# Transformer layer with forgetting attention, gated recurrence, feed-forward and layer norms

A Trainium2 kernel in Tile, and a series of changes to it. Each change is traced through the code, then its result is given.

The kernel first records every engine call in a `Plan`, which derives each call's predecessors from overlapping boxes and counts the calls on each tile. `schedule` then simulates five queues and the slots of each tag, and `issue` emits the calls sorted by their planned start, while Tile supplies the semaphores. In most projections the operands are split into float32r high and low parts, and `mm3` forms each product there with three PE matmuls into PSUM banks. Eight attention heads and four recurrent heads write `ya_d` and `yb_d`; these are gated, merged, normalised, passed through a feed-forward in three groups and normalised again. Most tags have between one and six buffers, so a tile waits until every call on an earlier holder of its slot has finished.

## The inputs

The reference program's inputs, by name, type and shape:

~~~text
x: float32 [1, 1024, 1024]
w_in: float32 [1, 1024, 5640]
b_fgate: float32 [1, 8]
hgrn_lb_logits: float32 [1, 512]
hgrn_norm_g: float32 [1, 128]
w_branch_a: float32 [1, 512, 1024]
w_branch_b: float32 [1, 512, 1024]
w_out: float32 [1, 1024, 1024]
ln1_g: float32 [1, 1024]
ln1_b: float32 [1, 1024]
w_ff_in: float32 [1, 1024, 5632]
w_ff_out: float32 [1, 2816, 1024]
ln2_g: float32 [1, 1024]
ln2_b: float32 [1, 1024]
~~~

## The kernel

This version passes the check below.

~~~python
import math
from contextlib import ExitStack
import numpy as np
import concourse.bass as bass
from concourse import mybir
from concourse._compat import with_exitstack
F32 = mybir.dt.float32
F32R = mybir.dt.float32r
BF16 = mybir.dt.bfloat16
U16 = mybir.dt.uint16
AF = mybir.ActivationFunctionType
ALU = mybir.AluOpType
PSUM = bass.MemoryType.PSUM
DRAM = bass.MemoryType.DRAM
P = 128
S = 1024
D = 1024
KC = D // P
NT = S // P
HA, DH = 8, 64
HB = 4
NB = 512
FF = 2816
NCH = FF // P
GROUPS = (8, 8, 6)
LATE = (11, 13, 15)
POOL_SCALE = True
POOL_BIAS = True
SLACK = 100.0
SWITCH = 300.0
ALPHA = 2.0 ** 0.25
LN_EPS = 1e-5
RMS_EPS = 1e-6
LEVELS = (64, 32, 16, 8, 4, 2, 1)
BIG = 1e30
class Queue:
    def __init__(self, plan, engine, name):
        self.plan, self.engine, self.name = plan, engine, name
    def __getattr__(self, method):
        return lambda *args, **kw: self.plan.add(self, method, args, kw)
class Plan:
    LAT = {"PE": 197.0, "ACT": 131.0, "DVE": 128.0, "POOL": 66.0, "SP": 1950.0}
    OWN = {"PE": 0.0, "ACT": 0.0, "DVE": 127.0, "POOL": 60.0, "SP": 1950.0}
    SETS = {AF.Exp: 0, AF.Ln: 0, AF.Sigmoid: 1, AF.Silu: 2}
    def __init__(self, tc):
        self.tc = tc
        self.calls, self.tiles, self.log, self.first = [], {}, {}, {}
        self.queues = {}
    def queue(self, name, engine):
        q = self.queues[name] = Queue(self, engine, name)
        return q
    def tile(self, pool, shape, dt, tag, name, bufs):
        t = pool.tile(shape, dt, tag=tag, name=name, bufs=bufs)
        self.tiles[t.tensor.name] = [tag, bufs, 0, 0.0]
        return t
    @staticmethod
    def box(ap):
        t = ap.tensor
        dims = ap.ap
        if str(ap.space).endswith(bass.MemoryType.DRAM):
            lo = ap.offset
            return t.name, (0, 1, lo, lo + 1 + sum(s * (n - 1) for s, n in dims))
        if str(ap.space).endswith(bass.MemoryType.PSUM):
            return t.name, (0, P, 0, 1 << 30)
        step = max(dims[0][0], 1)
        p0, lo = divmod(ap.offset, step)
        return t.name, (p0, p0 + dims[0][1], lo, lo + 1 + sum(s * (n - 1) for s, n in dims[1:]))
    def add(self, q, method, args, kw):
        outs, ins = [], []
        flat = list(args) + [v for k, v in kw.items() if k != "accum_out"]
        for i, v in enumerate(flat):
            if isinstance(v, bass.AP):
                (outs if i == 0 else ins).append(v)
        if "accum_out" in kw:
            outs.append(kw["accum_out"])
        if method == "copy_predicated":
            ins.append(outs[0])
        n = len(self.calls)
        pred = set()
        names = set()
        for writes, aps in ((False, ins), (True, outs)):
            for ap in aps:
                name, b = self.box(ap)
                names.add(name)
                seen = self.log.setdefault(name, [])
                keep = []
                for e in seen:
                    m, w, c = e
                    hit = c[0] < b[1] and b[0] < c[1] and c[2] < b[3] and b[2] < c[3]
                    if hit and (w or writes) and m != n:
                        pred.add(m)
                    if not (writes and m != n and b[0] <= c[0] and c[1] <= b[1] and b[2] <= c[2] and c[3] <= b[3]):
                        keep.append(e)
                keep.append((n, writes, b))
                self.log[name] = keep
        fresh = sorted(x for x in names if x in self.tiles)
        for name in fresh:
            self.tiles[name][2] += 1
            self.first.setdefault(name, n)
        self.calls.append((q, method, args, kw, pred, names, fresh, self.cost(q.name, method, outs, ins, kw)))
    def cost(self, eng, method, outs, ins, kw):
        o = outs[0]
        n = o.free_size()
        psum = any(str(a.space).endswith(bass.MemoryType.PSUM) for a in ins)
        if eng == "PE":
            dt = ins[0].dtype
            if method == "transpose":
                return 109.0
            if dt == F32:
                return 2 * max(112.0, n / 1.2 + 2)
            return max(n / 2.4 + 2.5, 60.0 if n <= 128 else 0)
        if eng == "ACT":
            d = n / 1.2 + (52 if psum else 94)
            if "accum_out" in kw:
                d += 93
            return d + 93 * sum(isinstance(kw.get(x), bass.AP) for x in ("scale", "bias"))
        if eng == "DVE":
            scal = sum(1 for a in ins if a.free_size() == 1 and n > 1)
            two = method in ("tensor_scalar", "tensor_copy") and not psum
            if method == "reciprocal":
                return 75.0
            if method == "bn_stats":
                n = ins[0].free_size()
            return n * (0.5208 if two else 1.0417) + 69 + 61 * min(scal, 2)
        if eng == "POOL":
            if method == "tensor_tensor" and kw.get("op") == ALU.pow:
                return 300 + 165 * n
            if method == "tensor_scalar":
                return n * 0.833 + 244
            return n * 2.35
        return o.partition_size() * n * 4 / 358.0 if False else float(o.nbytes()) / 358.0
    def kind(self, call):
        return next((self.SETS.get(x) for x in call[2] if isinstance(x, AF)), None)
    def schedule(self, slack, wait):
        calls = self.calls
        users = [[] for _ in calls]
        left = []
        for i, c in enumerate(calls):
            left.append(len(c[4]))
            for m in c[4]:
                users[m].append(i)
        ready = [0.0] * len(calls)
        avail = {q: [] for q in self.queues}
        free = {q: 600.0 for q in self.queues}
        dma_free = 0.0
        fifo, slots = {}, {}
        for name, i in sorted(self.first.items(), key=lambda kv: kv[1]):
            tag, bufs = self.tiles[name][:2]
            fifo.setdefault(tag, []).append(name)
            slots.setdefault(tag, [0.0] * bufs)
        head = dict.fromkeys(fifo, 0)
        for tag in fifo:
            fifo[tag].reverse()
        held = set()
        table = None
        order = {q: [] for q in self.queues}
        for i, c in enumerate(calls):
            if not left[i]:
                avail[c[0].name].append(i)
        done = 0
        self.times = [0.0] * len(calls)
        while done < len(calls):
            best = None
            for q, av in avail.items():
                for i in av:
                    t = max(free[q], ready[i])
                    ok = True
                    need = {}
                    for name in calls[i][6]:
                        if name in held:
                            continue
                        tag = self.tiles[name][0]
                        k = need.get(tag, 0)
                        if len(fifo[tag]) <= k or fifo[tag][-1 - k] != name:
                            ok = False
                            break
                        if len(slots[tag]) <= k:
                            ok = False
                            break
                        t = max(t, sorted(slots[tag])[k] + 60)
                        need[tag] = k + 1
                    if not ok:
                        continue
                    if q == "ACT":
                        kind = self.kind(calls[i])
                        if kind is not None and kind != table:
                            t += wait
                    if best is None or (t, i) < best[:2]:
                        best = (t, i, q)
            if best is None:
                raise RuntimeError("no call can be placed")
            t, i, q = best
            c = calls[i]
            avail[q].remove(i)
            d = c[7]
            if q == "SP":
                start = max(t + 100, dma_free)
                dma_free = start + d
                free[q] = t + 60
                fin = dma_free
            else:
                if q == "ACT":
                    kind = self.kind(c)
                    if kind is not None and kind != table:
                        table = kind
                        t -= wait
                        d += 1283
                fin = t + d
                free[q] = fin
            self.times[i] = t
            order[q].append((t, i))
            for name in c[6]:
                if name in held:
                    continue
                held.add(name)
                tag = self.tiles[name][0]
                fifo[tag].pop()
                s = slots[tag]
                s.remove(min(s))
            for name in c[5]:
                rec = self.tiles.get(name)
                if rec:
                    rec[2] -= 1
                    rec[3] = max(rec[3], fin + self.LAT[q])
                    if rec[2] == 0:
                        slots[rec[0]].append(rec[3])
            for u in users[i]:
                uq = calls[u][0].name
                lat = self.OWN[q] if uq == q else self.LAT[q]
                if uq == "PE" and q != "PE":
                    lat += slack
                elif uq == "POOL" and q != "POOL":
                    lat += 27
                ready[u] = max(ready[u], fin + lat)
                left[u] -= 1
                if not left[u]:
                    avail[uq].append(u)
            done += 1
        self.end = max(free.values())
        return sorted((t, i) for v in order.values() for t, i in v)
    def issue(self, slack, wait):
        order = self.schedule(slack, wait)
        table = None
        with self.tc.manual_schedule():
            for _, i in order:
                q, method, args, kw = self.calls[i][:4]
                kind = self.kind(self.calls[i]) if q.name == "ACT" else None
                if kind is not None and kind != table:
                    table = kind
                    if kind == 0:
                        q.engine.preload_act_table_set("natural_log_exp_and_others")
                getattr(q.engine, method)(*args, **kw)
@with_exitstack
def trunk(ctx: ExitStack, tc, a: dict, out: bass.AP):
    nc = tc.nc
    plan = Plan(tc)
    sync, act, dve, pool, pe = (plan.queue(n, e) for n, e in (
        ("SP", nc.sync), ("ACT", nc.scalar), ("DVE", nc.vector), ("POOL", nc.gpsimd), ("PE", nc.tensor)))
    cst = ctx.enter_context(tc.tile_pool(name="cst", bufs=1))
    root = ctx.enter_context(tc.tile_pool(name="root", bufs=1))
    ps = ctx.enter_context(tc.tile_pool(name="ps", bufs=1, space=PSUM))
    dram = ctx.enter_context(tc.tile_pool(name="dram", bufs=1, space=DRAM))
    BUFS = {"x": 4, "v": 1, "m": 1, "qk": 6, "kb": 4, "pf": 4, "hl": 2, "ph": 4, "tt": 4, "gt": 2,
            "wr0": 1, "wr1": 1, "wh0": 1, "wh1": 1, "wl0": 1, "wl1": 1}
    BANKS = {"s": 3, "pt": 2, "pv": 1, "g": 1, "h": 1}
    ALL = ("g", "h", "s", "s", "s", "pt", "pt", "pv")
    def bank(tag, name):
        return plan.tile(ps, [P, NB], F32, "ps_" + tag, name, BANKS[tag])
    def take(tag, shape, name, dt=F32):
        return plan.tile(root, [P] + shape, dt, tag, name, BUFS[tag])
    def full(tag, name, dt=F32):
        return take(tag, [S], name, dt)
    def half(tag, name, dt=F32):
        return take(tag, [NB], name, dt)
    def small(shape, name, bufs=4):
        return plan.tile(cst, shape, F32, "c_" + name, name, bufs)
    def keep(shape, name, dt=F32):
        return plan.tile(cst, shape, dt, "k_" + name, name, 1)
    def const(name, shape, dt=F32):
        t = keep(shape, name, dt)
        sync.dma_start(t, a[name])
        return t
    mm, tr = pe.matmul, pe.transpose
    def hs(i):
        return slice(i * NB, (i + 1) * NB)
    def blk(i):
        return slice(i * P, (i + 1) * P)
    def f(ap):
        return ap.bitcast(F32)
    def split(hi, lo, src):
        act.copy(hi, src)
        dve.tensor_sub(lo, src, f(hi))
    turn = [0]
    def lane_of(lane):
        if lane is None:
            lane = turn[0]
            turn[0] ^= 1
        return lane
    def raw_load(src, shape, name, lane=None):
        raw = take(f"wr{lane_of(lane)}", shape, name + "_r")
        sync.dma_start(raw, src)
        return raw
    def weights(src, shape, name, lane=None, raw=None):
        lane = lane_of(lane)
        if raw is None:
            raw = raw_load(src, shape, name, lane)
        hi = take(f"wh{lane}", shape, name + "_h", F32R)
        lo = take(f"wl{lane}", shape, name + "_l", F32R)
        split(hi, lo, raw)
        return hi, lo
    def mm3(o, lh, ll, rh, rl, first, last):
        mm(o, lh, rh, start=first, stop=False)
        mm(o, lh, rl, start=False, stop=False)
        mm(o, ll, rh, start=False, stop=last)
    xh = [take("x", [4, S], f"xh{i}", F32R) for i in range(2)]
    xl = [take("x", [4, S], f"xl{i}", F32R) for i in range(2)]
    def X(c):
        return xh[c // 4][:, c % 4, :], xl[c // 4][:, c % 4, :]
    def project(o, w, hf, kcs=KC, src=None):
        wh, wl = w
        for c in range(kcs):
            rh, rl = (src or X)(c)
            mm3(o, wh[:, c, :], wl[:, c, :], rh[:, hs(hf)], rl[:, hs(hf)], c == 0, c == kcs - 1)
    stage = ["qk"] * 6 + ["kb"] * 2
    acc = [bank(ALL[t], f"va_acc{t}") for t in range(NT)]
    for c2 in range(KC // 2):
        raws = []
        wraw = take("pf", [2, NB], f"wva{c2}_r")
        for j in range(2):
            raw = full(stage[2 * c2 + j], f"x{2 * c2 + j}_r")
            parts = [hs(0), hs(1)] if c2 == 0 else [slice(0, S)]
            for s_ in parts:
                sync.dma_start(raw[:, s_], a["xT"][2 * c2 + j][:, s_])
            if c2 == 0:
                sync.dma_start(wraw[:, j, :], a["w_va"][c2][:, j, :])
            elif j == 0:
                sync.dma_start(wraw, a["w_va"][c2])
            raws.append((raw, parts))
        lane = lane_of(None)
        wh = take(f"wh{lane}", [2, NB], f"wva{c2}_h", F32R)
        wl = take(f"wl{lane}", [2, NB], f"wva{c2}_l", F32R)
        for j in range(2):
            c = 2 * c2 + j
            h, l = X(c)
            raw, parts = raws[j]
            split(h[:, parts[0]], l[:, parts[0]], raw[:, parts[0]])
            split(wh[:, j, :], wl[:, j, :], wraw[:, j, :])
            for s_ in parts[1:]:
                split(h[:, s_], l[:, s_], raw[:, s_])
            for t in range(NT):
                mm3(acc[t], h[:, blk(t)], l[:, blk(t)], wh[:, j, :], wl[:, j, :], c == 0, c == KC - 1)
    va = take("v", [NT, NB], "va")
    for t in range(NT):
        (act.copy if t % 2 else dve.tensor_copy)(va[:, t, :], acc[t])
    ident = const("ident", [P, P])
    identb = const("identb", [P, P], BF16)
    causal = const("causal", [P, P], BF16)
    bf = const("bf", [HA, 1])
    box1 = take("m", [4, S], "box1")
    wfr = raw_load(a["w_f"], [KC, HA], "w_f", 0)
    wf = take("wh0", [KC, 5, HA], "wf", F32R)
    act.copy(wf[:, :, 0:4, :], wfr[:, :, None, :].to_broadcast([P, KC, 4, HA]))
    dve.tensor_sub(wf[:, :, 4, :], wfr, f(wf)[:, :, 0, :])
    fz, fa, fe, fu = (full("pf", n)[:HA] for n in ("fz", "fa", "fe", "fu"))
    for hf in range(2):
        fps = bank("gh"[hf], f"fps{hf}")
        for c in range(KC):
            for i, r in enumerate(X(c)):
                mm(fps[:5 * HA], wf[:, c].rearrange("p a b -> p (a b)"), r[:, hs(hf)],
                   start=c == 0 and i == 0, stop=c == KC - 1 and i == 1)
        dve.tensor_copy(fz[:, hs(hf)], fps[4 * HA:5 * HA])
        dve.tensor_add(fz[:, hs(hf)], fps[:HA], fz[:, hs(hf)])
    act.activation(fe, fz, AF.Abs, bias=bf, scale=1.0)
    dve.tensor_scalar(fa, fz, bf, 0.0, op0=ALU.add, op1=ALU.min)
    act.activation(fe, fe, AF.Exp, scale=-1.0)
    dve.tensor_scalar(fu, fe, 1.0, None, op0=ALU.add)
    act.activation(fz, fu, AF.Ln)
    dve.tensor_scalar(fu, fu, -1.0, None, op0=ALU.add)
    dve.tensor_sub(fe, fe, fu)
    act.activation(fu, fz, AF.Exp, scale=-1.0)
    dve.tensor_mul(fe, fe, fu)
    dve.tensor_add(fz, fz, fe)
    nf = box1[:HA, 3, :]
    dve.tensor_tensor_scan(nf, fz, fa, 0.0, op0=ALU.add, op1=ALU.subtract)
    nf_d = dram.tile([HA, S], F32, name="nf_d")
    sync.dma_start(nf_d, nf)
    ya_d = dram.tile([4, P, S], F32, name="ya_d")
    def qk_project(p):
        q2 = [full("qk", f"q2_{p}_{i}", F32R) for i in range(2)]
        k2 = [full("kb", f"k2_{p}_{i}", F32R) for i in range(2)]
        kl = full("qk", f"kl_{p}", F32R)
        for b in range(2):
            w = weights(a["w_qk"][b, p], [KC, P], f"w{'qk'[b]}{p}", b if p == 0 else 0)
            for hf in range(2):
                o = bank("g", f"{'qk'[b]}ps{p}_{hf}")
                project(o, w, hf)
                for i in range(2):
                    me, ot = slice(i * DH, (i + 1) * DH), slice((1 - i) * DH, (2 - i) * DH)
                    if b == 0:
                        act.activation(q2[i][me, hs(hf)], o[me], AF.Copy, scale=0.125)
                        dve.scalar_tensor_tensor(q2[i][ot, hs(hf)], o[me], 0.125, f(q2[i])[me, hs(hf)],
                                                 op0=ALU.mult, op1=ALU.subtract)
                    else:
                        act.copy(k2[i][me, hs(hf)], o[me])
                        act.copy(k2[i][ot, hs(hf)], o[me])
                        dve.tensor_sub(kl[me, hs(hf)], o[me], f(k2[i])[me, hs(hf)])
        return q2, k2, kl
    def attention(p, qk):
        q2, k2, kl = qk
        ya = box1[:, 2 + p % 2, :]
        for i in range(2):
            h = 2 * p + i
            me = slice(i * DH, (i + 1) * DH)
            nfb = box1[:, h % 2, :]
            sync.dma_start(nfb, nf_d[h].partition_broadcast(P))
            vhl = take("hl", [NT, 2, DH], f"vhl{h}", F32R)
            vsrc = va[:, :, h * DH:(h + 1) * DH]
            split(vhl[:, :, 0, :], vhl[:, :, 1, :], vsrc)
            pr = []
            for qb in range(NT):
                n = (qb + 1) * P
                pt = full("pf", f"p{h}_{qb}") if qb > 3 else half("ph", f"p{h}_{qb}")
                mx = small([P, 2], "mx")
                for ci, c0 in enumerate(range(0, n, NB)):
                    w = min(NB, n - c0)
                    diag = c0 + w == n
                    sc = bank("s", f"s{h}_{qb}_{ci}")
                    mm(sc[:, :w], q2[i][:, blk(qb)], k2[i][:, c0:c0 + w], start=True, stop=False)
                    mm(sc[:, :w], q2[i][me, blk(qb)], kl[me, c0:c0 + w], start=False, stop=not diag)
                    if diag:
                        mm(sc[:, w - P:w], identb, causal, start=False, stop=True)
                    dve.tensor_tensor_reduce(pt[:, c0:c0 + w], sc[:, :w], nfb[:, c0:c0 + w], op0=ALU.add,
                                             op1=ALU.max, scale=1.0, scalar=-3e38, accum_out=mx[:, ci:ci + 1])
                nm = small([P, 1], "nm")
                if n > NB:
                    dve.tensor_scalar(nm, mx[:, 0:1], mx[:, 1:2], -1.0, op0=ALU.max, op1=ALU.mult)
                else:
                    dve.tensor_scalar(nm, mx[:, 0:1], -1.0, None, op0=ALU.mult)
                sm = small([P, 1], "sm")
                act.activation(pt[:, :n], pt[:, :n], AF.Exp, bias=nm, scale=1.0, accum_out=sm)
                rs = small([P, 1], "rs")
                dve.reciprocal(rs, sm)
                if POOL_SCALE:
                    pool.tensor_scalar(pt[:, :n], pt[:, :n], rs, 1.0, op0=ALU.mult, op1=ALU.mult)
                else:
                    dve.tensor_scalar(pt[:, :n], pt[:, :n], rs, None, op0=ALU.mult)
                pr.append(pt)
                if qb % 4 < 3:
                    continue
                g = qb // 4
                pv = bank("pv", f"pv{h}_{g}")
                for j in range(qb + 1):
                    i0 = max(j - 4 * g, 0)
                    off = i0 * P
                    tp = bank("pt", f"pt{h}_{g}_{j}")
                    for qi in range(i0, 4):
                        tr(tp[:, blk(qi)], pr[4 * g + qi][:, blk(j)], ident)
                    th = half("tt", f"th{h}_{g}_{j}", F32R)
                    tl = half("tt", f"tl{h}_{g}_{j}", F32R)
                    split(th[:, off:], tl[:, off:], tp[:, off:])
                    vj = vhl[:, j].rearrange("p a b -> p (a b)")
                    mm(pv[:, off:], vj, th[:, off:], start=j == 0, stop=False)
                    mm(pv[:, off:], vj, tl[:, off:], start=False, stop=j == qb)
                tmp = half("tt", f"pvt{h}_{g}")
                act.copy(tmp[:DH], pv[DH:])
                dve.tensor_add(ya[me, hs(g)], pv[:DH], tmp[:DH])
        sync.dma_start(ya_d[p], ya)
    reset = const("reset", [P, P])
    lmask = const("lmask", [P, len(LEVELS), 64], U16)
    ng = const("ng", [P, 1])
    lbl = const("lbl", [P, HB])
    lbt = keep([P, 4, HB], "lbt")
    lbe, lbs, lb, olb = (lbt[:, i, :] for i in range(4))
    mhalf = keep([P, 4], "mhalf")
    dve.memset(mhalf, -0.5)
    dve.tensor_sub(lbe, lbl, lbl)
    act.activation(lbe, lbe, AF.Exp)
    dve.reciprocal(lbs, lbe)
    dve.tensor_mul(lbs, lbs, lbe)
    dve.tensor_sub(lb, lbs, lbs)
    dve.tensor_scalar(olb, lb, -1.0, 1.0, op0=ALU.mult, op1=ALU.add)
    yb_d = dram.tile([4, P, S], F32, name="yb_d")
    def hgrn_project(h):
        q, fk, sg = (full("qk", f"hb{n}{h}") for n in "qfg")
        vt = box1[:, 2 + h % 2, :]
        for bi, dst in ((1, fk), (0, q), (2, sg), (3, vt)):
            w = weights(a["w_b"][bi, h], [KC, P], f"wb{bi}_{h}", 0)
            for hf in range(2):
                o = bank("g", f"bps{bi}_{h}_{hf}")
                project(o, w, hf)
                d = dst[:, hs(hf)]
                if bi == 3:
                    act.copy(d, o)
                    tp = bank("pt", f"vtp{h}_{hf}")
                    for t in range(4):
                        tr(tp[:, blk(t)], d[:, blk(t)], ident)
                    act.copy(d, tp)
                    continue
                act.activation(d, o, AF.Sigmoid)
                if bi == 0:
                    dve.tensor_mul(d, o, d)
        return q, fk, sg, vt
    def hgrn(h, qfg, box):
        q, fk, sg, vt = qfg
        k = full("kb", f"hk{h}")
        b = full("kb", f"hbb{h}")
        dve.tensor_scalar(fk, fk, olb[:, h:h + 1], lb[:, h:h + 1], op0=ALU.mult, op1=ALU.add)
        pool.tensor_scalar(k, fk, -1.0, 1.0, op0=ALU.mult, op1=ALU.add)
        act.activation(fk, fk, AF.Ln)
        for w in range(NT):
            dve.tensor_tensor_scan(b[:, blk(w)], reset, fk[:, blk(w)], 0.0, op0=ALU.mult, op1=ALU.add)
        bw = b.rearrange("p (w t) -> p w t", t=P)
        at = full("pf", f"at{h}")
        eb = full("pf", f"eb{h}")
        qeb = full("pf", f"qeb{h}")
        kd = full("pf", f"kd{h}")
        kdt = box[:, h % 2, :]
        st = box[:, 2 + h % 2, :]
        def V(w):
            return vt[:, blk(w)]
        def diagonal():
            for hf in range(2):
                dg = bank("s", f"dg{h}_{hf}")
                for w in range(4):
                    mm(dg[:, blk(w)], k[:, blk(4 * hf + w)], q[:, blk(4 * hf + w)], start=True, stop=True)
                dve.tensor_mul(at[:, hs(hf)].rearrange("p (w t) -> p w t", t=P),
                               dg.rearrange("p (w t) -> p w t", t=P), ident[:, None, :].to_broadcast([P, 4, P]))
        def level(li):
            L = LEVELS[li]
            nb = S // (2 * L)
            e = box1[:, li % 2, :]
            ev = e.rearrange("p (n a l) -> p n a l", a=2, l=L)
            bv = b.rearrange("p (n t) -> p n t", t=2 * L)
            dve.tensor_sub(e.rearrange("p (n t) -> p n t", t=2 * L), bv,
                           bv[:, :, L - 1:L].to_broadcast([P, nb, 2 * L]))
            act.activation(ev[:, :, 0, :], ev[:, :, 0, :], AF.Exp, scale=-1.0)
            act.activation(ev[:, :, 1, :], ev[:, :, 1, :], AF.Exp)
            ke = full("hl", f"ke{h}_{li}")
            dve.tensor_mul(ke, k, e)
            qe = half("ph", f"qe{h}_{li}")
            dve.tensor_mul(qe.rearrange("p (n l) -> p n l", l=L),
                           q.rearrange("p (n a l) -> p n a l", a=2, l=L)[:, :, 1, :], ev[:, :, 1, :])
            lp = bank("s", f"lp{h}_{li}")
            for w in range(NT):
                mm(lp[:, w * 64:(w + 1) * 64], ke[:, blk(w)], qe[:, w * 64:(w + 1) * 64], start=True, stop=True)
            nw = 64 // L
            dve.copy_predicated(
                at.rearrange("p (w n a l) -> p w n a l", n=nw, a=2, l=L)[:, :, :, 1, :],
                lmask[:, li, :].rearrange("p (n l) -> p n l", l=L)[:, None].to_broadcast([P, NT, nw, L]),
                lp.rearrange("p (w n l) -> p w n l", n=nw, l=L))
        def states():
            act.activation(eb, b, AF.Exp)
            dve.tensor_sub(kd.rearrange("p (w t) -> p w t", t=P), bw, bw[:, :, P - 1:P].to_broadcast([P, NT, P]))
            act.activation(kd, kd, AF.Exp, scale=-1.0)
            dve.tensor_mul(kd, kd, k)
            for hf in range(2):
                tp = bank("pt", f"kdt{h}_{hf}")
                for w in range(4):
                    tr(tp[:, blk(w)], kd[:, blk(4 * hf + w)], ident)
                act.copy(kdt[:, hs(hf)], tp)
            dve.tensor_mul(qeb, q, eb)
            for hf in range(2):
                up = bank("pt", f"up{h}_{hf}")
                for w in range(4):
                    ww = 4 * hf + w
                    if ww == NT - 1:
                        continue
                    mm(up[:, blk(w)], kdt[:, blk(ww)], V(ww), start=True, stop=True)
                    if ww == 0:
                        dve.tensor_copy(st[:, blk(1)], up[:, blk(0)])
                    else:
                        dve.scalar_tensor_tensor(st[:, blk(ww + 1)], st[:, blk(ww)],
                                                 eb[:, ww * P + P - 1:ww * P + P], up[:, blk(w)],
                                                 op0=ALU.mult, op1=ALU.add)
        diagonal()
        for li in range(4):
            level(li)
        states()
        for li in range(4, len(LEVELS)):
            level(li)
        for hf in range(2):
            op = bank("pv", f"op{h}_{hf}")
            ss = small([P, 4], "ss")
            for w in range(4):
                ww = 4 * hf + w
                mm(op[:, blk(w)], at[:, blk(ww)], V(ww), start=True, stop=ww == 0)
                if ww:
                    mm(op[:, blk(w)], qeb[:, blk(ww)], st[:, blk(ww)], start=False, stop=True)
            ob = half("tt", f"ob{h}_{hf}")
            for w in range(4):
                act.activation(ob[:, blk(w)], op[:, blk(w)], AF.Square, accum_out=ss[:, w:w + 1])
            dve.tensor_scalar(ss, ss, 1.0 / P, RMS_EPS, op0=ALU.mult, op1=ALU.add)
            rr = small([P, 4], "rr")
            pool.tensor_tensor(rr, ss, mhalf, op=ALU.pow)
            dve.tensor_mul(ob.rearrange("p (w t) -> p w t", t=P), op.rearrange("p (w t) -> p w t", t=P),
                           rr[:, :, None].to_broadcast([P, 4, P]))
            tp = bank("pt", f"ot{h}_{hf}")
            for w in range(4):
                tr(tp[:, blk(w)], ob[:, blk(w)], ident)
            y = half("ph", f"yb{h}_{hf}")
            dve.scalar_tensor_tensor(y, tp, ng, sg[:, hs(hf)], op0=ALU.mult, op1=ALU.mult)
            sync.dma_start(yb_d[h, :, hs(hf)], y)
    gate_d = dram.tile([2, KC, P, S], F32, name="gate_d")
    def gate(n, lane):
        i, fb = divmod(n, KC)
        w = weights(a["w_g"][i, fb], [KC, P], f"wg{i}_{fb}", lane)
        for hf in range(2):
            o = bank("gh"[lane], f"gps{i}_{fb}_{hf}")
            project(o, w, hf)
            t = half("gt", f"gt{i}_{fb}_{hf}")
            act.copy(t, o)
            sync.dma_start(gate_d[i, fb, :, hs(hf)], t)
    qk = qk_project(0)
    for p in range(4):
        attention(p, qk)
        if p < 3:
            qk = qk_project(p + 1)
        else:
            qfg = hgrn_project(0)
    box = take("v", [4, S], "box")
    for h in range(HB):
        hgrn(h, qfg, box)
        if h < HB - 1:
            qfg = hgrn_project(h + 1)
    for n in range(2 * KC):
        gate(n, 0 if n in LATE else 1)
    UTAGS = ["qk"] * 6 + ["hl"] * 2 + ["kb"] * 4 + ["pf"] * 4
    mraw = [take("v", [4, S], "m0"), take("m", [4, S], "m1")]
    mh, ml = [], []
    for i in range(2):
        mh.append(take("x", [KC, NB], f"mh{i}", F32R))
        ml.append(take("x", [KC, NB], f"ml{i}", F32R))
    CYC = ("g", "h", "s", "s", "s")
    nbank = 0
    for i, src in enumerate((ya_d, yb_d)):
        yh, yl = [], []
        for c in range(4):
            raw = raw_load(src[c], [S], f"yr{i}{c}")
            yh.append(full(UTAGS[8 * i + 2 * c], f"yh{i}{c}", F32R))
            yl.append(full(UTAGS[8 * i + 2 * c + 1], f"yl{i}{c}", F32R))
            split(yh[c], yl[c], raw)
        for fb in range(KC):
            mf = mraw[fb // 4][:, fb % 4, :]
            if fb % 2 == 0:
                wp = weights(a["w_p"][i, fb // 2], [2, 4, P], f"wp{i}_{fb}")
            w = [t[:, fb % 2] for t in wp]
            for hf in range(2):
                sg = half("ph", f"sg{i}_{fb}_{hf}")
                sync.dma_start(sg, gate_d[i, fb, :, hs(hf)])
                act.activation(sg, sg, AF.Sigmoid)
                o = bank(CYC[nbank % 5], f"pps{i}_{fb}_{hf}")
                nbank += 1
                project(o, w, hf, 4, lambda c: (yh[c], yl[c]))
                if i == 0:
                    dve.tensor_mul(mf[:, hs(hf)], o, sg)
                else:
                    dve.tensor_mul(sg, o, sg)
                    dve.tensor_add(sg, mf[:, hs(hf)], sg)
                    split(mh[hf][:, fb, :], ml[hf][:, fb, :], sg)
    z = [full(UTAGS[i], f"z{i}") for i in (0, 1, 2, 3, 4, 5, 8, 9)]
    REST = [UTAGS[i] for i in (10, 11, 6, 7, 12, 13, 14, 15)]
    for t in range(NT):
        sync.dma_start(z[t], a["x"][blk(t), :])
    def mtok(t, c):
        s_ = blk(t % 4)
        return mh[t // 4][:, c, s_], ml[t // 4][:, c, s_]
    lnst = take("gt", [NT, 2, 6], "lnst")
    def lnrow(gname, bname):
        res = []
        for name, tag in ((gname, "ph"), (bname, "tt")):
            two = [half(tag, f"{name}{i}") for i in range(2)]
            for i in range(2):
                sync.dma_start(two[i], a[name][hs(i)].partition_broadcast(P))
            res.append(two)
        return res
    def stats(t, hf):
        dve.bn_stats(lnst[:, t, hf, :], z[t][:, hs(hf)])
    def layer_norm(t, gb, last=False):
        mv = small([P, 2], "mv")
        dve.bn_aggr(mv, lnst[:, t].rearrange("p a b -> p (a b)"))
        ve = small([P, 1], "ve")
        dve.tensor_scalar(ve, mv[:, 1:2], LN_EPS, None, op0=ALU.add)
        rstd = small([P, 1], "rstd")
        pool.tensor_tensor(rstd, ve, mhalf[:, :1], op=ALU.pow)
        nmr = small([P, 1], "nmr")
        dve.tensor_scalar(nmr, mv[:, 0:1], rstd, -1.0, op0=ALU.mult, op1=ALU.mult)
        for hf in range(2):
            zt = z[t][:, hs(hf)]
            if last and hf:
                dve.tensor_scalar(zt, zt, rstd, nmr, op0=ALU.mult, op1=ALU.add)
            else:
                act.activation(zt, zt, AF.Identity, bias=nmr, scale=rstd)
            dve.tensor_mul(zt, zt, gb[0][hf])
            (dve if last or not POOL_BIAS else pool).tensor_add(zt, zt, gb[1][hf])
    acc = [bank(ALL[t], f"o_acc{t}") for t in range(NT)]
    for c2 in range(KC // 2):
        w = weights(a["w_o"][0, c2], [2, NB], f"wo{c2}")
        for j in range(2):
            c = 2 * c2 + j
            for t in range(NT):
                lh, ll = mtok(t, c)
                mm3(acc[t], lh, ll, w[0][:, j, :], w[1][:, j, :], c == 0, c == KC - 1)
    for t in range(NT):
        zt = z[t][:, hs(0)]
        dve.scalar_tensor_tensor(zt, zt, ALPHA, acc[t], op0=ALU.mult, op1=ALU.add)
    wo1 = []
    for c2 in range(KC // 2):
        raw = raw_load(a["w_o"][1, c2], [2, NB], f"wo1_{c2}")
        wo1.append([take(REST[2 * c2 + j], [2, NB], f"wo1{'hl'[j]}{c2}", F32R) for j in range(2)])
        split(*wo1[c2], raw)
    for t in range(NT):
        stats(t, 0)
    gb1 = lnrow("ln1_g", "ln1_b")
    xt = []
    for t in range(NT):
        o = bank("gh"[t % 2], f"o1_{t}")
        for c in range(KC):
            lh, ll = mtok(t, c)
            mm3(o, lh, ll, wo1[c // 2][0][:, c % 2, :], wo1[c // 2][1][:, c % 2, :], c == 0, c == KC - 1)
        zt = z[t][:, hs(1)]
        dve.scalar_tensor_tensor(zt, zt, ALPHA, o, op0=ALU.mult, op1=ALU.add)
        stats(t, 1)
        layer_norm(t, gb1)
        if t % 4 == 0:
            tags = ("x", "x") if t else ("v", "m")
            xt.append([take(tags[j], [KC, NB], f"x1{'hl'[j]}{t // 4}", F32R) for j in range(2)])
        th, tl = xt[t // 4]
        for g in range(2):
            tp = bank("pt", f"x1t{t}_{g}")
            for c in range(4):
                tr(tp[:, blk(c)], z[t][:, blk(4 * g + c)], ident)
            s_ = blk(t % 4)
            split(th[:, 4 * g:4 * g + 4, s_], tl[:, 4 * g:4 * g + 4, s_], tp.rearrange("p (c t) -> p c t", t=P))
    ch0 = 0
    for gi, gn in enumerate(GROUPS):
        final = gi == len(GROUPS) - 1
        four = [take("x", [4, S], f"a{'hl'[j]}{gi}", F32R) for j in range(2)]
        A = []
        for ci in range(gn):
            c_ = ch0 + ci
            if ci < 4:
                A.append([four[j][:, ci, :] for j in range(2)])
            else:
                A.append([full(REST[2 * (ci - 4) + j], f"a{'hl'[j]}{gi}_{ci}", F32R) for j in range(2)])
            wg = weights(a["w_ff"][c_, 1], [KC, P], f"wg{c_}", 0)
            wu = weights(a["w_ff"][c_, 0], [KC, P], f"wu{c_}", 1)
            sls = []
            for w, tags in ((wg, ("pt", "pt")), (wu, ("g", "h"))):
                for hf in range(2):
                    o = bank(tags[hf], f"{'gu'[w is wu]}ps{c_}_{hf}")
                    for c in range(KC):
                        mm3(o, w[0][:, c, :], w[1][:, c, :], xt[hf][0][:, c, :], xt[hf][1][:, c, :],
                            c == 0, c == KC - 1)
                    if w is wg:
                        sl = half("tt", f"sl{c_}_{hf}")
                        act.activation(sl, o, AF.Silu)
                        sls.append(sl)
                    else:
                        ar = half("ph", f"ar{c_}_{hf}")
                        dve.tensor_mul(ar, o, sls[hf])
                        split(A[ci][0][:, hs(hf)], A[ci][1][:, hs(hf)], ar)
        def add(t, hf, o):
            zt = z[t][:, hs(hf)]
            if gi == 0:
                dve.scalar_tensor_tensor(zt, zt, ALPHA, o, op0=ALU.mult, op1=ALU.add)
            else:
                dve.tensor_add(zt, zt, o)
        for hf in range(1 if final else 2):
            acc = [bank(ALL[t], f"f_acc{gi}_{hf}_{t}") for t in range(NT)]
            for c2 in range(gn // 2):
                w = weights(a["w_fo"][hf, ch0 // 2 + c2], [2, NB], f"wfo{gi}_{hf}_{c2}")
                for j in range(2):
                    ci = 2 * c2 + j
                    for t in range(NT):
                        mm3(acc[t], A[ci][0][:, blk(t)], A[ci][1][:, blk(t)], w[0][:, j, :], w[1][:, j, :],
                            ci == 0, ci == gn - 1)
            for t in range(NT):
                add(t, hf, acc[t])
        if final:
            wl_ = [take(tag, [gn, NB], f"wfo1{j}", F32R) for j, tag in enumerate(("v", "m"))]
            for c2 in range(gn // 2):
                raw = raw_load(a["w_fo"][1, ch0 // 2 + c2], [2, NB], f"wfol{c2}")
                split(wl_[0][:, 2 * c2:2 * c2 + 2, :], wl_[1][:, 2 * c2:2 * c2 + 2, :], raw)
            for t in range(NT):
                stats(t, 0)
            gb2 = lnrow("ln2_g", "ln2_b")
            for t in range(NT):
                o = bank("gh"[t % 2], f"f1_{t}")
                for ci in range(gn):
                    mm3(o, A[ci][0][:, blk(t)], A[ci][1][:, blk(t)], wl_[0][:, ci, :], wl_[1][:, ci, :],
                        ci == 0, ci == gn - 1)
                add(t, 1, o)
                stats(t, 1)
                layer_norm(t, gb2, t == NT - 1)
                if t == NT - 1:
                    for hf in range(2):
                        sync.dma_start(out[blk(t), hs(hf)], z[t][:, hs(hf)])
                else:
                    sync.dma_start(out[blk(t), :], z[t])
        ch0 += gn
    plan.issue(SLACK, SWITCH)
def _constants():
    import ml_dtypes
    s = np.arange(P)
    ident = np.eye(P, dtype=np.float32)
    causal = np.where(s[None, :] > s[:, None], np.float32(-BIG), np.float32(0)).astype(ml_dtypes.bfloat16)
    reset = np.ones((P, P), np.float32)
    reset[:, 0] = 0
    lmask = np.zeros((P, len(LEVELS), 64), np.uint16)
    for li, L in enumerate(LEVELS):
        t = s.reshape(-1, 2, L)[:, 1, :].reshape(-1)
        lmask[:, li, :] = (s[:, None] // (2 * L) == t[None, :] // (2 * L)) & (s[:, None] % (2 * L) < L)
    return {"ident": ident, "identb": ident.astype(ml_dtypes.bfloat16), "causal": causal, "reset": reset,
            "lmask": lmask}
def _layout(x, w_in, b_fgate, hgrn_lb_logits, hgrn_norm_g, w_branch_a, w_branch_b, w_out, ln1_g, ln1_b,
            w_ff_in, w_ff_out, ln2_g, ln2_b):
    c = np.ascontiguousarray
    x = np.asarray(x)[0]
    w = np.asarray(w_in)[0]
    off = np.cumsum([0, 512, 512, 512, HA, 512, 512, 512, 512, D, D])
    def cols(i):
        return w[:, off[i]:off[i + 1]]
    def blocks(m):
        k, n = m.shape
        return m.reshape(k // P, P, n // P, P).transpose(2, 1, 0, 3)
    def pairs(m):
        k, n = m.shape
        return m.reshape(k // (2 * P), 2, P, n // NB, NB).transpose(3, 0, 2, 1, 4)
    wff = np.asarray(w_ff_in)[0]
    return {
        "xT": c(x.T.reshape(KC, P, S)),
        "x": c(x),
        "w_va": c(pairs(cols(2))[0]),
        "w_f": c(cols(3).reshape(KC, P, HA).transpose(1, 0, 2)),
        "w_qk": c(np.stack([blocks(cols(0)), blocks(cols(1))])),
        "w_b": c(np.stack([blocks(cols(4)), blocks(cols(5)), blocks(cols(7)), blocks(cols(6))])),
        "w_g": c(np.stack([blocks(cols(8)), blocks(cols(9))])),
        "w_p": c(np.stack([blocks(np.asarray(v)[0]).reshape(4, 2, P, 4, P).transpose(0, 2, 1, 3, 4)
                           for v in (w_branch_a, w_branch_b)])),
        "w_o": c(pairs(np.asarray(w_out)[0])),
        "w_ff": c(np.stack([blocks(wff[:, :FF]), blocks(wff[:, FF:])], axis=1)),
        "w_fo": c(pairs(np.asarray(w_ff_out)[0])),
        "bf": c(np.asarray(b_fgate)[0].reshape(HA, 1)),
        "lbl": c(np.asarray(hgrn_lb_logits)[0].reshape(HB, P).T),
        "ng": c(np.asarray(hgrn_norm_g)[0].reshape(P, 1)),
        "ln1_g": c(np.asarray(ln1_g)[0]), "ln1_b": c(np.asarray(ln1_b)[0]),
        "ln2_g": c(np.asarray(ln2_g)[0]), "ln2_b": c(np.asarray(ln2_b)[0]),
    }
def kernel(**inputs):
    import concourse.bacc as bacc
    import concourse.tile as tile
    from concourse.bass_utils import run_bass_kernel_spmd
    nc = bacc.Bacc("TRN2", target_bir_lowering=False, num_devices=1)
    arrays, args = {}, {}
    for name, v in {**_layout(**inputs), **_constants()}.items():
        arrays["in_" + name] = v
        args[name] = nc.dram_tensor("in_" + name, v.shape, mybir.dt.from_np(v.dtype), kind="ExternalInput").ap()
    out = nc.dram_tensor("out_y", (S, D), F32, kind="ExternalOutput").ap()
    with tile.TileContext(nc) as tc:
        trunk(tc, args, out)
    r = run_bass_kernel_spmd(nc, [arrays], core_ids=[0])
    return r.results[0]["out_y"].reshape(1, S, D)
~~~

## The check

Each version is built for the chip and then run in the instruction-level simulator with its race detector on. The run must end, and the outputs must be finite and agree with the reference within bounds. A version can fail by a data race (a PSUM bank conflict among them), a semaphore race, a deadlock, NaN or inf, wrong values, a read of memory that it has not written, or a refusal by the build. The simulator fills memory that was never written with NaN and refuses most reads of bytes that still belong to an earlier tile. Tile gives a tile its slot at its first write; tiles of one tag take their slots in the order in which the code first writes them, while other ready work may be reordered; a deadlock over slots is found when the kernel is built.

## Change 1, to the kernel above

~~~diff
--- before.py
+++ after.py
@@ -27,7 +27,6 @@
 POOL_SCALE = True
 POOL_BIAS = True
 SLACK = 100.0
-SWITCH = 300.0
 ALPHA = 2.0 ** 0.25
 LN_EPS = 1e-5
 RMS_EPS = 1e-6
@@ -113,7 +112,9 @@
             d = n / 1.2 + (52 if psum else 94)
             if "accum_out" in kw:
                 d += 93
-            return d + 93 * sum(isinstance(kw.get(x), bass.AP) for x in ("scale", "bias"))
+            if isinstance(kw.get("scale"), bass.AP):
+                d += 186
+            return d
         if eng == "DVE":
             scal = sum(1 for a in ins if a.free_size() == 1 and n > 1)
             two = method in ("tensor_scalar", "tensor_copy") and not psum
@@ -126,12 +127,10 @@
             if method == "tensor_tensor" and kw.get("op") == ALU.pow:
                 return 300 + 165 * n
             if method == "tensor_scalar":
-                return n * 0.833 + 244
+                return n * 0.99
             return n * 2.35
         return o.partition_size() * n * 4 / 358.0 if False else float(o.nbytes()) / 358.0
-    def kind(self, call):
-        return next((self.SETS.get(x) for x in call[2] if isinstance(x, AF)), None)
-    def schedule(self, slack, wait):
+    def schedule(self, slack):
         calls = self.calls
         users = [[] for _ in calls]
         left = []
@@ -141,7 +140,7 @@
                 users[m].append(i)
         ready = [0.0] * len(calls)
         avail = {q: [] for q in self.queues}
-        free = {q: 600.0 for q in self.queues}
+        free = {q: 0.0 for q in self.queues}
         dma_free = 0.0
         fifo, slots = {}, {}
         for name, i in sorted(self.first.items(), key=lambda kv: kv[1]):
@@ -181,10 +180,6 @@
                         need[tag] = k + 1
                     if not ok:
                         continue
-                    if q == "ACT":
-                        kind = self.kind(calls[i])
-                        if kind is not None and kind != table:
-                            t += wait
                     if best is None or (t, i) < best[:2]:
                         best = (t, i, q)
             if best is None:
@@ -200,10 +195,10 @@
                 fin = dma_free
             else:
                 if q == "ACT":
-                    kind = self.kind(c)
-                    if kind is not None and kind != table:
-                        table = kind
-                        t -= wait
+                    func = next((x for x in c[2] if isinstance(x, AF)), None)
+                    s = self.SETS.get(func)
+                    if s is not None and s != table:
+                        table = s
                         d += 1283
                 fin = t + d
                 free[q] = fin
@@ -226,11 +221,11 @@
                         slots[rec[0]].append(rec[3])
             for u in users[i]:
                 uq = calls[u][0].name
-                lat = self.OWN[q] if uq == q else self.LAT[q]
-                if uq == "PE" and q != "PE":
+                lat = self.LAT[q]
+                if uq == q and q != "SP":
+                    lat = 60.0 if q == "DVE" else 0.0 if q == "PE" else 40.0
+                elif uq == "PE":
                     lat += slack
-                elif uq == "POOL" and q != "POOL":
-                    lat += 27
                 ready[u] = max(ready[u], fin + lat)
                 left[u] -= 1
                 if not left[u]:
@@ -238,17 +233,11 @@
             done += 1
         self.end = max(free.values())
         return sorted((t, i) for v in order.values() for t, i in v)
-    def issue(self, slack, wait):
-        order = self.schedule(slack, wait)
-        table = None
+    def issue(self, slack=100.0):
+        order = self.schedule(slack)
         with self.tc.manual_schedule():
             for _, i in order:
                 q, method, args, kw = self.calls[i][:4]
-                kind = self.kind(self.calls[i]) if q.name == "ACT" else None
-                if kind is not None and kind != table:
-                    table = kind
-                    if kind == 0:
-                        q.engine.preload_act_table_set("natural_log_exp_and_others")
                 getattr(q.engine, method)(*args, **kw)
 @with_exitstack
 def trunk(ctx: ExitStack, tc, a: dict, out: bass.AP):
@@ -390,7 +379,7 @@
         k2 = [full("kb", f"k2_{p}_{i}", F32R) for i in range(2)]
         kl = full("qk", f"kl_{p}", F32R)
         for b in range(2):
-            w = weights(a["w_qk"][b, p], [KC, P], f"w{'qk'[b]}{p}", b if p == 0 else 0)
+            w = weights(a["w_qk"][b, p], [KC, P], f"w{'qk'[b]}{p}", 0)
             for hf in range(2):
                 o = bank("g", f"{'qk'[b]}ps{p}_{hf}")
                 project(o, w, hf)
@@ -572,8 +561,9 @@
                         dve.scalar_tensor_tensor(st[:, blk(ww + 1)], st[:, blk(ww)],
                                                  eb[:, ww * P + P - 1:ww * P + P], up[:, blk(w)],
                                                  op0=ALU.mult, op1=ALU.add)
+        level(0)
         diagonal()
-        for li in range(4):
+        for li in range(1, 4):
             level(li)
         states()
         for li in range(4, len(LEVELS)):
@@ -798,7 +788,7 @@
                 else:
                     sync.dma_start(out[blk(t), :], z[t])
         ch0 += gn
-    plan.issue(SLACK, SWITCH)
+    plan.issue(SLACK)
 def _constants():
     import ml_dtypes
     s = np.arange(P)
~~~

The change simplifies the planner's cost and latency figures, drops the switch wait and the table preload, puts both pair-zero `w_qk` loads on lane 0, and calls `level(0)` before `diagonal()`. Two things are to be checked: whether one-buffer `wh0` and `wl0` can serve both loads in turn, and whether every `copy_predicated` into `at` finds `at` already written and its result survives to the matmul.

`wr0`, `wh0` and `wl0` have one buffer each. The q weights are read by 2 halves × 8 chunks × 3 = 48 matmuls, whose results leave bank `g` for `q2`. None of these calls reads a k weight, so they finish and release the slots. The k weights' DMA and `split` then make the next first writes. The lane holds.

`level(0)` has L = 64. Its `copy_predicated` is now the first write to `at`, and it stores only where `lmask` is set: rows s below 64, columns 64 to 127 of each of 8 windows. `diagonal` follows. Its two `dve.tensor_mul` calls cover columns 0 to 511 and 512 to 1023, overlapping that box, so `pred` keeps them after it. They fill all of `at` with `dg` times `ident`, which is zero off the diagonal.

Every level-0 entry thus becomes zero before `mm(op[:, blk(w)], at[:, blk(ww)], V(ww), ...)` reads `at`. `st` carries only earlier windows, so positions 64 to 127 of each window lose positions 0 to 63. The output is finite and wrong.

Verdict: it gives wrong values.

Result: the version gave wrong values.

~~~text
output 0 (1, 1024, 1024): relative error 3.808e-02 (under 2e-2 is asked for); farthest at (0, 832, 743): -2.327855348587036 for 2.1289031505584717
~~~

## Change 2, to the kernel above

~~~diff
--- before.py
+++ after.py
@@ -244,11 +244,6 @@
         with self.tc.manual_schedule():
             for _, i in order:
                 q, method, args, kw = self.calls[i][:4]
-                kind = self.kind(self.calls[i]) if q.name == "ACT" else None
-                if kind is not None and kind != table:
-                    table = kind
-                    if kind == 0:
-                        q.engine.preload_act_table_set("natural_log_exp_and_others")
                 getattr(q.engine, method)(*args, **kw)
 @with_exitstack
 def trunk(ctx: ExitStack, tc, a: dict, out: bass.AP):
~~~

The change removes from `issue` the lines that track the activation table and call `preload_act_table_set`, so only the planned calls are emitted. Two things are to be checked: whether every `Exp`, `Ln`, `Sigmoid` and `Silu` activation still runs with a table set that holds its function, and whether the emitted order still meets every dependency and slot claim without the preloads.

`SETS` puts `Exp` and `Ln` in set 0, `Sigmoid` in 1 and `Silu` in 2. The removed lines called the preload only when `kind` became 0, so `Sigmoid` and `Silu` already ran without one. The Trainium skill's page "ScalarE: Activation LUTs" states that a compiler pass puts a table load before every activation that needs one. `Exp` and `Ln` are covered by the same pass. A different choice of set costs load time and leaves the function present.

The preload was never an entry of `calls`: it had no tile, no `pred` and no place in the list. `schedule` is untouched. The `t += wait` of selection and the `t -= wait` of placement test the same `table`, so they cancel and `t` stays at or above `ready[i]`, which is no less than `fin` of each predecessor plus a latency of zero or more. Costs are positive, so predecessors sort first. A claim needs `sorted(slots[tag])[k] + 60`, and a slot returns at `rec[3]`, after all calls on its old tile. Dependencies and slots are both served.

Verdict: it passes the check.

Result: the version passed the check.

## Change 3, on top of change 2

~~~diff
--- before.py
+++ after.py
@@ -27,7 +27,6 @@
 POOL_SCALE = True
 POOL_BIAS = True
 SLACK = 100.0
-SWITCH = 300.0
 ALPHA = 2.0 ** 0.25
 LN_EPS = 1e-5
 RMS_EPS = 1e-6
@@ -39,8 +38,7 @@
     def __getattr__(self, method):
         return lambda *args, **kw: self.plan.add(self, method, args, kw)
 class Plan:
-    LAT = {"PE": 197.0, "ACT": 131.0, "DVE": 128.0, "POOL": 66.0, "SP": 1950.0}
-    OWN = {"PE": 0.0, "ACT": 0.0, "DVE": 127.0, "POOL": 60.0, "SP": 1950.0}
+    LAT = {"PE": 190.0, "ACT": 190.0, "DVE": 130.0, "POOL": 160.0, "SP": 1950.0}
     SETS = {AF.Exp: 0, AF.Ln: 0, AF.Sigmoid: 1, AF.Silu: 2}
     def __init__(self, tc):
         self.tc = tc
@@ -93,10 +91,13 @@
                         keep.append(e)
                 keep.append((n, writes, b))
                 self.log[name] = keep
-        fresh = sorted(x for x in names if x in self.tiles)
-        for name in fresh:
-            self.tiles[name][2] += 1
-            self.first.setdefault(name, n)
+        fresh = []
+        for name in names:
+            if name in self.tiles:
+                self.tiles[name][2] += 1
+                if name not in self.first:
+                    self.first[name] = n
+                    fresh.append(name)
         self.calls.append((q, method, args, kw, pred, names, fresh, self.cost(q.name, method, outs, ins, kw)))
     def cost(self, eng, method, outs, ins, kw):
         o = outs[0]
@@ -113,7 +114,9 @@
             d = n / 1.2 + (52 if psum else 94)
             if "accum_out" in kw:
                 d += 93
-            return d + 93 * sum(isinstance(kw.get(x), bass.AP) for x in ("scale", "bias"))
+            if isinstance(kw.get("scale"), bass.AP):
+                d += 186
+            return d
         if eng == "DVE":
             scal = sum(1 for a in ins if a.free_size() == 1 and n > 1)
             two = method in ("tensor_scalar", "tensor_copy") and not psum
@@ -126,12 +129,10 @@
             if method == "tensor_tensor" and kw.get("op") == ALU.pow:
                 return 300 + 165 * n
             if method == "tensor_scalar":
-                return n * 0.833 + 244
+                return n * 0.99
             return n * 2.35
         return o.partition_size() * n * 4 / 358.0 if False else float(o.nbytes()) / 358.0
-    def kind(self, call):
-        return next((self.SETS.get(x) for x in call[2] if isinstance(x, AF)), None)
-    def schedule(self, slack, wait):
+    def schedule(self, slack):
         calls = self.calls
         users = [[] for _ in calls]
         left = []
@@ -141,7 +142,7 @@
                 users[m].append(i)
         ready = [0.0] * len(calls)
         avail = {q: [] for q in self.queues}
-        free = {q: 600.0 for q in self.queues}
+        free = {q: 0.0 for q in self.queues}
         dma_free = 0.0
         fifo, slots = {}, {}
         for name, i in sorted(self.first.items(), key=lambda kv: kv[1]):
@@ -181,10 +182,6 @@
                         need[tag] = k + 1
                     if not ok:
                         continue
-                    if q == "ACT":
-                        kind = self.kind(calls[i])
-                        if kind is not None and kind != table:
-                            t += wait
                     if best is None or (t, i) < best[:2]:
                         best = (t, i, q)
             if best is None:
@@ -200,10 +197,10 @@
                 fin = dma_free
             else:
                 if q == "ACT":
-                    kind = self.kind(c)
-                    if kind is not None and kind != table:
-                        table = kind
-                        t -= wait
+                    func = next((x for x in c[2] if isinstance(x, AF)), None)
+                    s = self.SETS.get(func)
+                    if s is not None and s != table:
+                        table = s
                         d += 1283
                 fin = t + d
                 free[q] = fin
@@ -226,11 +223,11 @@
                         slots[rec[0]].append(rec[3])
             for u in users[i]:
                 uq = calls[u][0].name
-                lat = self.OWN[q] if uq == q else self.LAT[q]
-                if uq == "PE" and q != "PE":
+                lat = self.LAT[q]
+                if uq == q and q != "SP":
+                    lat = 60.0 if q == "DVE" else 0.0 if q == "PE" else 40.0
+                elif uq == "PE":
                     lat += slack
-                elif uq == "POOL" and q != "POOL":
-                    lat += 27
                 ready[u] = max(ready[u], fin + lat)
                 left[u] -= 1
                 if not left[u]:
@@ -238,9 +235,8 @@
             done += 1
         self.end = max(free.values())
         return sorted((t, i) for v in order.values() for t, i in v)
-    def issue(self, slack, wait):
-        order = self.schedule(slack, wait)
-        table = None
+    def issue(self, slack=100.0):
+        order = self.schedule(slack)
         with self.tc.manual_schedule():
             for _, i in order:
                 q, method, args, kw = self.calls[i][:4]
@@ -385,7 +381,7 @@
         k2 = [full("kb", f"k2_{p}_{i}", F32R) for i in range(2)]
         kl = full("qk", f"kl_{p}", F32R)
         for b in range(2):
-            w = weights(a["w_qk"][b, p], [KC, P], f"w{'qk'[b]}{p}", b if p == 0 else 0)
+            w = weights(a["w_qk"][b, p], [KC, P], f"w{'qk'[b]}{p}", 0)
             for hf in range(2):
                 o = bank("g", f"{'qk'[b]}ps{p}_{hf}")
                 project(o, w, hf)
@@ -793,7 +789,7 @@
                 else:
                     sync.dma_start(out[blk(t), :], z[t])
         ch0 += gn
-    plan.issue(SLACK, SWITCH)
+    plan.issue(SLACK)
 def _constants():
     import ml_dtypes
     s = np.arange(P)
~~~

The change replaces the planner's latency and cost figures, drops the switch wait, moves pair zero's k weights to lane 0, and lists a tile in `fresh` only at its first recorded call. Two things are to be checked: whether no other call on a tile can be placed before the call that claims its slot, and whether `fresh` and `fifo` agree when one call first touches several tiles.

For `qb` 4 to 7 two reduces write `pt`: `ci` 0 columns 0 to 511, `ci` 1 those from 512, with `mx` columns 0 and 1. The boxes are disjoint, so neither is in the other's `pred`. Only `ci` 0 carries `pt` in `fresh`, so `ci` 1 can be placed with no `pf` test. The second place holds: one loop fills `first` and `fresh`, and the sort that builds `fifo` is stable.

`p0_4` to `p0_7` hold all 4 `pf` slots until their PE transposes. Head 1 shares the pair's `q2` and `k2`, and `s1_4_0`, `s1_4_1`, `s1_5_0` fill all 3 `s` banks. The plan places `ci` 1 of `p1_4`, returns the bank of `s1_4_1`, and puts the matmul into `s1_5_1` on PE ahead of those transposes.

Tile asks for the slot of `p1_4` at that reduce, its first write. The reduce waits for the transposes, the transposes stand behind the matmul, and the matmul waits for a bank whose readers all write `p1_4` or `p1_5` and need `pf`. The circle is closed.

Verdict: it deadlocks.

Result: the version deadlocked.

~~~text
DeadlockException: Deadlock detected!
Tile p1_4_269 (needed by I-2689, InstCustomDveAnt from kernel.py::243) is waiting for a slot of tag 'pf' of pool 'root' (bufs=4); all of that tag's slots are held by p0_4_176, p0_5_183, p0_6_190, p0_7_197.
Tile s1_5_1_279 (needed by I-2702, InstMatmult from kernel.py::243) is waiting for a slot of tag 'ps_s' of pool 'ps' (bufs=3); all of that tag's slots are held by s1_4_0_271, s1_4_1_272, s1_5_0_278.
If the tiles on a line above must be live at the same time, raise bufs= for their tag or give some of them another tag.
  line 850, in kernel: with tile.TileContext(nc) as tc:
~~~

## Change 4, on top of change 2

~~~diff
--- before.py
+++ after.py
@@ -27,7 +27,6 @@
 POOL_SCALE = True
 POOL_BIAS = True
 SLACK = 100.0
-SWITCH = 300.0
 ALPHA = 2.0 ** 0.25
 LN_EPS = 1e-5
 RMS_EPS = 1e-6
@@ -39,8 +38,7 @@
     def __getattr__(self, method):
         return lambda *args, **kw: self.plan.add(self, method, args, kw)
 class Plan:
-    LAT = {"PE": 197.0, "ACT": 131.0, "DVE": 128.0, "POOL": 66.0, "SP": 1950.0}
-    OWN = {"PE": 0.0, "ACT": 0.0, "DVE": 127.0, "POOL": 60.0, "SP": 1950.0}
+    LAT = {"PE": 190.0, "ACT": 190.0, "DVE": 130.0, "POOL": 160.0, "SP": 1950.0}
     SETS = {AF.Exp: 0, AF.Ln: 0, AF.Sigmoid: 1, AF.Silu: 2}
     def __init__(self, tc):
         self.tc = tc
@@ -113,7 +111,9 @@
             d = n / 1.2 + (52 if psum else 94)
             if "accum_out" in kw:
                 d += 93
-            return d + 93 * sum(isinstance(kw.get(x), bass.AP) for x in ("scale", "bias"))
+            if isinstance(kw.get("scale"), bass.AP):
+                d += 186
+            return d
         if eng == "DVE":
             scal = sum(1 for a in ins if a.free_size() == 1 and n > 1)
             two = method in ("tensor_scalar", "tensor_copy") and not psum
@@ -126,12 +126,10 @@
             if method == "tensor_tensor" and kw.get("op") == ALU.pow:
                 return 300 + 165 * n
             if method == "tensor_scalar":
-                return n * 0.833 + 244
+                return n * 0.99
             return n * 2.35
         return o.partition_size() * n * 4 / 358.0 if False else float(o.nbytes()) / 358.0
-    def kind(self, call):
-        return next((self.SETS.get(x) for x in call[2] if isinstance(x, AF)), None)
-    def schedule(self, slack, wait):
+    def schedule(self, slack):
         calls = self.calls
         users = [[] for _ in calls]
         left = []
@@ -141,7 +139,7 @@
                 users[m].append(i)
         ready = [0.0] * len(calls)
         avail = {q: [] for q in self.queues}
-        free = {q: 600.0 for q in self.queues}
+        free = {q: 0.0 for q in self.queues}
         dma_free = 0.0
         fifo, slots = {}, {}
         for name, i in sorted(self.first.items(), key=lambda kv: kv[1]):
@@ -181,10 +179,6 @@
                         need[tag] = k + 1
                     if not ok:
                         continue
-                    if q == "ACT":
-                        kind = self.kind(calls[i])
-                        if kind is not None and kind != table:
-                            t += wait
                     if best is None or (t, i) < best[:2]:
                         best = (t, i, q)
             if best is None:
@@ -200,10 +194,10 @@
                 fin = dma_free
             else:
                 if q == "ACT":
-                    kind = self.kind(c)
-                    if kind is not None and kind != table:
-                        table = kind
-                        t -= wait
+                    func = next((x for x in c[2] if isinstance(x, AF)), None)
+                    s = self.SETS.get(func)
+                    if s is not None and s != table:
+                        table = s
                         d += 1283
                 fin = t + d
                 free[q] = fin
@@ -226,11 +220,11 @@
                         slots[rec[0]].append(rec[3])
             for u in users[i]:
                 uq = calls[u][0].name
-                lat = self.OWN[q] if uq == q else self.LAT[q]
-                if uq == "PE" and q != "PE":
+                lat = self.LAT[q]
+                if uq == q and q != "SP":
+                    lat = 60.0 if q == "DVE" else 0.0 if q == "PE" else 40.0
+                elif uq == "PE":
                     lat += slack
-                elif uq == "POOL" and q != "POOL":
-                    lat += 27
                 ready[u] = max(ready[u], fin + lat)
                 left[u] -= 1
                 if not left[u]:
@@ -238,9 +232,8 @@
             done += 1
         self.end = max(free.values())
         return sorted((t, i) for v in order.values() for t, i in v)
-    def issue(self, slack, wait):
-        order = self.schedule(slack, wait)
-        table = None
+    def issue(self, slack=100.0):
+        order = self.schedule(slack)
         with self.tc.manual_schedule():
             for _, i in order:
                 q, method, args, kw = self.calls[i][:4]
@@ -385,7 +378,7 @@
         k2 = [full("kb", f"k2_{p}_{i}", F32R) for i in range(2)]
         kl = full("qk", f"kl_{p}", F32R)
         for b in range(2):
-            w = weights(a["w_qk"][b, p], [KC, P], f"w{'qk'[b]}{p}", b if p == 0 else 0)
+            w = weights(a["w_qk"][b, p], [KC, P], f"w{'qk'[b]}{p}", 0)
             for hf in range(2):
                 o = bank("g", f"{'qk'[b]}ps{p}_{hf}")
                 project(o, w, hf)
@@ -793,7 +786,7 @@
                 else:
                     sync.dma_start(out[blk(t), :], z[t])
         ch0 += gn
-    plan.issue(SLACK, SWITCH)
+    plan.issue(SLACK)
 def _constants():
     import ml_dtypes
     s = np.arange(P)
~~~

The change replaces the planner's latency and cost figures, drops `OWN` and the switch wait, and loads pair zero's k weights on lane 0. Two things are to be checked: whether the k weights can take `wr0`, `wh0` and `wl0` once the q weights release them, and whether the sorted order from `schedule` first writes each tag's tiles in an order their slots can serve.

On lane 0 the q weights' raw tile is read by `act.copy` and `dve.tensor_sub`, then frees `wr0` for the k weights' DMA. `wh0` and `wl0` serve 2 × 8 × 3 = 48 q matmuls into bank `g`, evacuated into `q2`. No call in that chain reads a k weight, so it ends, and the k `split` first writes the single buffers after it.

A claim takes the head of `fifo[tag]` at no less than `sorted(slots[tag])[k] + 60`. A slot returns only when `rec[2]` is 0, at the largest `fin + self.LAT[q]` over all calls on the old tile, so the claim sorts after them all. `fresh` lists every tile of a call, so the first call placed on a tile claims it. Later calls skip the test, but a recycled tile's first writers share one queue, where `free[q]` keeps them behind the claim, or depend on it.

With no wait added or subtracted, `t` is at least `ready[i]`. Same-queue latencies are 60, 0, 40 or 1950 and every cost is positive, so predecessors sort first too. The list is itself an order that slots and dependencies can follow.

Verdict: it passes the check.

Result: the version passed the check.

## Change 5, on top of change 4

~~~diff
--- before.py
+++ after.py
@@ -38,7 +38,8 @@
     def __getattr__(self, method):
         return lambda *args, **kw: self.plan.add(self, method, args, kw)
 class Plan:
-    LAT = {"PE": 190.0, "ACT": 190.0, "DVE": 130.0, "POOL": 160.0, "SP": 1950.0}
+    LAT = {"PE": 197.0, "ACT": 131.0, "DVE": 128.0, "POOL": 66.0, "SP": 1950.0}
+    OWN = {"PE": 0.0, "ACT": 0.0, "DVE": 127.0, "POOL": 60.0, "SP": 1950.0}
     SETS = {AF.Exp: 0, AF.Ln: 0, AF.Sigmoid: 1, AF.Silu: 2}
     def __init__(self, tc):
         self.tc = tc
~~~

The change sets the planner's `LAT` table to new per-engine values and adds an `OWN` table beside it. Two things are to be checked: whether the order that `schedule` returns under these values still first writes each tag's tiles in an order their slots can serve, and whether every call still follows all calls in its `pred` set when same-queue latencies come from the constants in `schedule`.

`LAT` is read in two places: `rec[3] = max(rec[3], fin + self.LAT[q])` and `lat = self.LAT[q]`. All five values are positive, from 66 to 1950. A slot therefore returns later than the finish of every call on its old tile, and a claim starts at that time plus 60 or more, so it sorts behind all of them. `pf` shows it: `p1_4` is claimed by whichever of its two reduces is placed first, since `fresh` lists `pt` for both, and only after one of the 4 slots held by `p0_4` to `p0_7` is back. Its other reduce is on DVE too, where `free[q]` keeps it behind the claim. Slots serve the order.

Between two calls of one queue the latency becomes 60 on DVE, 0 on PE and 40 on ACT or POOL; on SP it stays 1950. `OWN` does not enter that expression. `ready[u]` is at least `fin`, and `fin` is `t + d` with positive `d`, or `dma_free`, which is over 100 past `t`. A successor's `t` is at least its `ready`, so each call in `pred` has a smaller `t` and is emitted earlier, even where the latency is 0.

Verdict: it passes the check.

Result: the version passed the check.

## Change 6, to the kernel above

~~~diff
--- before.py
+++ after.py
@@ -181,10 +181,6 @@
                         need[tag] = k + 1
                     if not ok:
                         continue
-                    if q == "ACT":
-                        kind = self.kind(calls[i])
-                        if kind is not None and kind != table:
-                            t += wait
                     if best is None or (t, i) < best[:2]:
                         best = (t, i, q)
             if best is None:
@@ -200,10 +196,10 @@
                 fin = dma_free
             else:
                 if q == "ACT":
-                    kind = self.kind(c)
-                    if kind is not None and kind != table:
-                        table = kind
-                        t -= wait
+                    func = next((x for x in c[2] if isinstance(x, AF)), None)
+                    s = self.SETS.get(func)
+                    if s is not None and s != table:
+                        table = s
                         d += 1283
                 fin = t + d
                 free[q] = fin
~~~

The change removes the table-switch wait from candidate selection in `schedule` and looks the activation function up inline when charging 1283 for a switch. Two things are to be checked: whether the list sorted by `t` still first writes each tag's tiles in an order their slots can serve, and whether the preloads that `issue` derives from `kind` still suit every activation in the new order.

A candidate's `t` is now the maximum of `free[q]`, `ready[i]` and, for an unheld tile, `sorted(slots[tag])[k] + 60`. Nothing is added at selection, and the matching `t -= wait` is gone from placement too, so the `t` stored in `order` is the one that passed the tests. Predecessors have finished by `ready[i]` and costs are positive, so they sort first. A slot returns at `rec[3]`, past the finish of all calls on its old tile, so a claim sorts after them. The 1283 only lengthens an ACT call's `d`, moving later work back with it. A recycled tile's other first writers share the claim's queue or depend on it, so they sort after the claim. Each tag's order can be served.

`issue` still calls `kind` on the sorted list. ACT calls have rising `t` through `free["ACT"]`, so it sees them in queue order. On each change to 0 it preloads `natural_log_exp_and_others`, which the Trainium skill's page "ScalarE: Activation LUTs" lists as holding both exp and ln. After a `Sigmoid` or `Silu`, `table` is 1 or 2, so the next `Exp` preloads again. For those two, the same page has a compiler pass place the load. Every activation finds its function.

Verdict: it passes the check.

Result: the version passed the check.

## Change 7, on top of change 4

~~~diff
--- before.py
+++ after.py
@@ -91,10 +91,13 @@
                         keep.append(e)
                 keep.append((n, writes, b))
                 self.log[name] = keep
-        fresh = sorted(x for x in names if x in self.tiles)
-        for name in fresh:
-            self.tiles[name][2] += 1
-            self.first.setdefault(name, n)
+        fresh = []
+        for name in names:
+            if name in self.tiles:
+                self.tiles[name][2] += 1
+                if name not in self.first:
+                    self.first[name] = n
+                    fresh.append(name)
         self.calls.append((q, method, args, kw, pred, names, fresh, self.cost(q.name, method, outs, ins, kw)))
     def cost(self, eng, method, outs, ins, kw):
         o = outs[0]
@@ -149,7 +152,6 @@
         head = dict.fromkeys(fifo, 0)
         for tag in fifo:
             fifo[tag].reverse()
-        held = set()
         table = None
         order = {q: [] for q in self.queues}
         for i, c in enumerate(calls):
@@ -165,8 +167,6 @@
                     ok = True
                     need = {}
                     for name in calls[i][6]:
-                        if name in held:
-                            continue
                         tag = self.tiles[name][0]
                         k = need.get(tag, 0)
                         if len(fifo[tag]) <= k or fifo[tag][-1 - k] != name:
@@ -204,9 +204,6 @@
             self.times[i] = t
             order[q].append((t, i))
             for name in c[6]:
-                if name in held:
-                    continue
-                held.add(name)
                 tag = self.tiles[name][0]
                 fifo[tag].pop()
                 s = slots[tag]
~~~

The change lists a tile in `fresh` only at its first recorded call and removes the `held` set, so that call alone checks and claims the slot. Two things are to be checked: whether each tile's slot is taken once from `slots` and returned only after its last call, and whether no other call on a tile can be placed before the call that claims its slot.

Each tile now stands in one call's `c[6]`, so `fifo[tag].pop()` and `s.remove(min(s))` run once per tile. `rec[2]` counts every call that names the tile, and the slot returns when it reaches 0. The accounting holds without `held`.

For `qb` 4 to 7 two reduces write `pt`: `ci` 0 columns 0 to 511, `ci` 1 those from 512. Their boxes are disjoint, so neither is in the other's `pred`, and only `ci` 0 carries `pt` in `fresh`. `ci` 1 can be placed first, untested. `p0_4` to `p0_7` hold all 4 `pf` slots until PE transposes them, while head 1's `s1_4_0`, `s1_4_1` and `s1_5_0` fill the 3 `s` banks. The plan places `ci` 1 of `p1_4`, returns the bank of `s1_4_1`, and sets the matmul into `s1_5_1` ahead of those transposes on PE.

Tile wants a `pf` slot at that reduce, the first write of `p1_4`. It waits for the transposes; they queue behind the matmul; the matmul waits for a bank; all three banks are read only by reduces into `p1_4` or `p1_5`, which lack `pf` slots. No step can move.

Verdict: it deadlocks.

Result: the version deadlocked.

~~~text
DeadlockException: Deadlock detected!
Tile p1_4_269 (needed by I-2689, InstCustomDveAnt from kernel.py::237) is waiting for a slot of tag 'pf' of pool 'root' (bufs=4); all of that tag's slots are held by p0_4_176, p0_5_183, p0_6_190, p0_7_197.
Tile s1_5_1_279 (needed by I-2702, InstMatmult from kernel.py::237) is waiting for a slot of tag 'ps_s' of pool 'ps' (bufs=3); all of that tag's slots are held by s1_4_0_271, s1_4_1_272, s1_5_0_278.
If the tiles on a line above must be live at the same time, raise bufs= for their tag or give some of them another tag.
  line 844, in kernel: with tile.TileContext(nc) as tc:
~~~
